# A change to a kernel

A Trainium2 kernel in raw Bass. Each change is traced through the code before it is run; then its result is given, and at the end why.

## The inputs

From the reference program:

~~~python
D_MODEL = 1024
BATCH = 1
SEQ = 512
DEPTH = 1
DEC_BATCH = 8
DEC_SEQ = 1
PAST_LEN = 4096
PAGE_SIZE = 128
D_A = D_MODEL
D_B = D_MODEL
D_C = D_MODEL
K_A = 3
K_B = 31
CHUNK = 128
C_GROUPS = 8
C_HEAD = D_C // C_GROUPS
N_BRANCH = 3
SPLIT_WIDTHS = (D_A, D_A, D_A, D_B, D_B, D_C, D_C, N_BRANCH * D_MODEL)
D_IN_TOTAL = 3 * D_A + 2 * D_B + 2 * D_C + N_BRANCH * D_MODEL
N_EXPERTS = 16
N_EXPERT_GROUPS = 4
EXPERTS_PER_GROUP = N_EXPERTS // N_EXPERT_GROUPS
TOP_K = 2
D_EXPERT = D_MODEL // 2
ALPHA = (2 * DEPTH) ** 0.25
BETA = (8 * DEPTH) ** -0.25
LN_EPS = 1e-5
kernel_name = 'parallel_conv_chunkmlp_moe_decode_step'
_drawn_inputs = setup_inputs
def setup_inputs(seed: int = 0) -> dict:
    key = jax.random.key(seed)
    ks = iter(jax.random.split(key, 40))
    f32 = jnp.float32
    def nrm(shape, scale):
        return jax.random.normal(next(ks), shape, f32) * scale
    return {
        'x_prompt': nrm((BATCH, SEQ, D_MODEL), 1.0),
        'x_sample': nrm((DEC_BATCH, DEC_SEQ, D_MODEL), 1.0),
        'state_conv_a': nrm((DEPTH, DEC_BATCH, K_A - 1, D_A), 1.0),
        'state_conv_b': nrm((DEPTH, DEC_BATCH, K_B - 1, D_B), 1.0),
        'w_in': nrm((DEPTH, D_MODEL, D_IN_TOTAL), D_MODEL ** -0.5),
        'conv_a_w': nrm((DEPTH, K_A, D_A), K_A ** -0.5),
        'w_a_out': nrm((DEPTH, D_A, D_MODEL), BETA * D_A ** -0.5),
        'conv_b_w': nrm((DEPTH, K_B, D_B), K_B ** -0.5),
        'conv_b_bias': nrm((DEPTH, D_B), 0.02),
        'norm_b_g': 1.0 + nrm((DEPTH, D_B), 0.1),
        'norm_b_b': nrm((DEPTH, D_B), 0.02),
        'w_b_out': nrm((DEPTH, D_B, D_MODEL), BETA * D_B ** -0.5),
        'v_norm_g': 1.0 + nrm((DEPTH, D_C), 0.1),
        'v_norm_b': nrm((DEPTH, D_C), 0.02),
        'w_spatial': nrm((DEPTH, C_GROUPS, CHUNK, CHUNK), CHUNK ** -0.5),
        'b_spatial': 1.0 + nrm((DEPTH, C_GROUPS, CHUNK), 0.1),
        'w_c_out': nrm((DEPTH, D_C, D_MODEL), BETA * D_C ** -0.5),
        'w_o': nrm((DEPTH, D_MODEL, D_MODEL), BETA * D_MODEL ** -0.5),
        'ln1_g': 1.0 + nrm((DEPTH, D_MODEL), 0.1),
        'ln1_b': nrm((DEPTH, D_MODEL), 0.02),
        'router_w': nrm((D_MODEL, N_EXPERTS), D_MODEL ** -0.5),
        'router_b': nrm((N_EXPERTS,), 0.01),
        'expert_w_gate': nrm((DEPTH, N_EXPERTS, D_MODEL, D_EXPERT), D_MODEL ** -0.5),
        'expert_w_up': nrm((DEPTH, N_EXPERTS, D_MODEL, D_EXPERT), D_MODEL ** -0.5),
        'expert_w_down': nrm((DEPTH, N_EXPERTS, D_EXPERT, D_MODEL), BETA * D_EXPERT ** -0.5),
        'ln2_g': 1.0 + nrm((DEPTH, D_MODEL), 0.1),
        'ln2_b': nrm((DEPTH, D_MODEL), 0.02),
    }
def setup_inputs(seed=0):
    import zlib
    import numpy as np
    out = dict(_drawn_inputs(seed))
    spreads = {}
    factors = {'norm_b_b': 8.0, 'v_norm_b': 2.778, 'ln2_b': 2.816, 'conv_b_bias': 3.829}
    for name, (base, spread) in spreads.items():
        noise = np.random.default_rng([zlib.crc32(name.encode()), seed]).standard_normal(out[name].shape)
        drawn = base * np.exp(spread * noise) if base else spread * noise
        out[name] = __import__('jax').numpy.asarray(drawn.astype(out[name].dtype))
    for name, factor in factors.items():
        out[name] = (out[name] * factor).astype(out[name].dtype)
    return out
~~~

## The kernel

This version passes the check below. Parts that the changes do not touch are left out, as marked.

~~~python
from contextlib import ExitStack, nullcontext
import concourse.bass as bass
from concourse import mybir
F32 = mybir.dt.float32
F32R = mybir.dt.float32r
BF16 = mybir.dt.bfloat16
I32 = mybir.dt.int32
ALU = mybir.AluOpType
ACT = mybir.ActivationFunctionType
AX = mybir.AxisListType
P = 128
D = 1024
KB = D // P
TP, TS = 512, 8
T = TP + TS
HALF = T // 2
NTB = 5
KA, KC = 3, 31
E, EF = 16, 512
FB = EF // P
GROUPS, PER_GROUP = 4, 4
# ... lines 22 to 25 left out
C = 96
PASSES = -(-T // C)
TURN = [PER_GROUP * (t % GROUPS) + t // GROUPS for t in range(E)]
# ... lines 29 to 50 left out
class Tally:
    def __init__(self, eng, sem, start=0):
        self.eng, self.sem, self.base, self.n, self.var = eng, sem, start, 0, None
    def inc(self, ins):
        ins.then_inc(self.sem, 1)
        self.n += 1
    def value(self, lag=0):
        now = self.base + self.n - lag
        return now if self.var is None else self.var + now
    def wait(self, lag=0):
        self.eng.wait_ge(self.sem, self.value(lag))
    def enter(self, i, per):
        self.outer, self.per, self.var, self.n0 = self.n, per, i * per, self.n
    def leave(self, count):
        assert self.n - self.n0 == self.per, (self.n - self.n0, self.per)
        self.var, self.n = None, self.n0 + self.per * count
def rep(ap, axis, n):
    v = ap.unsqueeze(axis)
    shape = list(v.shape)
    shape[axis] = n
    return v.to_broadcast(shape)
def build(nc, x_prompt, x_sample, state_conv_a, state_conv_b, w_in, conv_a_w, w_a_out, conv_b_w, conv_b_bias,
# ... lines 73 to 76 left out
    y_rows = nc.dram_tensor("y_rows", (PASSES * E * C, D), F32, kind="Internal").ap()
# ... lines 78 to 85 left out
    with ExitStack() as ctx:
# ... lines 87 to 96 left out
        def place(name, where, shape, dt=F32, plus=0):
            return nc.alloc_sbuf_tensor_at(name, shape, dt, offset=at[where] + plus)
        def sb(name, shape, dt=F32):
            size = 1
            for n in shape[1:]:
                size *= n
            region(name, size * (2 if dt == BF16 else 4))
            return place(name, name, shape, dt)
        def sem(name):
            return ctx.enter_context(nc.semaphore(name))
# ... lines 107 to 127 left out
        WB = KB * EF * 4
# ... lines 129 to 135 left out
        y_a = place("y_a", "X_HI", [P, NTB, D])
        h_back = place("h_back", "X_HI", [P, NTB, D], plus=NTB * D * 4)
        ln2_rows = place("ln2_rows", "X_HI", [P, 2, D], plus=2 * NTB * D * 4)
        y_b = place("y_b", "Q_HI", [P, NTB, D])
        CS = D // (P // TS)
        sy_a, sy_b, sh_back = y_a[:, 4, 0:CS], y_b[:, 4, 0:CS], h_back[:, 4, 0:CS]
        sln2 = h_back[:, 4, CS:3 * CS].rearrange("p (i c) -> p i c", i=2)
# ... lines 143 to 151 left out
        ident = sb("ident", [P, P])
# ... lines 153 to 161 left out
        eps_t = sb("eps_t", [P, 2])
# ... lines 163 to 167 left out
        probs, oh1, oh2, t1, t2, posm = (place(f"router{i}", "b_pad", [P, NTB, E], plus=i * NTB * E * 4) for i in range(6))
# ... lines 169 to 172 left out
        s_pair, s_over = sb("s_pair", [P, 2, NTB]), sb("s_over", [P, 2, NTB, PASSES - 1])
        s_pos, s_add = sb("s_pos", [P, 2, NTB]), sb("s_add", [P, 2, NTB])
# ... lines 175 to 181 stand in the diff
                 place("h_tok2", "bs", [P, D]), place("h_tok3", "ws_t", [P, D]), place("h_tok4", "ev0", [TS, D])]
        hs_hi = place("hs_hi", "ev0", [P, 2, KB, C], F32R)
        hs_lo = place("hs_lo", "bs", [P, 2, KB, C], F32R)
# ... lines 185 to 190 stand in the diff
        u = place("u", "ws_t", [C, EF], plus=2016)
        u_hi = place("u_hi", "ev4", [P, FB, C], F32R, plus=C * 4)
# ... lines 193 to 196 left out
        iota = ev[4][:, 0:C]
# ... lines 198 to 203 left out
        r_tok = sb("r_tok", [P, NTB])
        agg = sb("agg", [P, 2, 4])
        assert cursor[0] <= nc.sbuf_usable_end - 64, (cursor[0], nc.sbuf_usable_end)
        pr = [ctx.enter_context(nc.psum_tensor(f"pr{i}", [P, 2, 512], F32)) for i in range(2)]
        work = [ctx.enter_context(nc.psum_tensor(f"work{i}", [P, 2, 512], F32)) for i in range(2)]
# ... lines 209 to 219 left out
        dve_chain = sem("dve_chain")
# ... lines 221 to 243 left out
        states_out = sem("states_out")
        slots_ready = sem("slots_ready")
# ... lines 246 to 258 stand in the diff
                self.onehot_ready, self.ids_mm, self.ids_ready = sem(tag + "onehot"), sem(tag + "ids_mm"), sem(tag + "ids_ready")
                self.gathered = sem(tag + "gathered")
                self.turned, self.hs_hi_ready, self.hs_lo_ready = sem(tag + "turned"), sem(tag + "hs_hi"), sem(tag + "hs_lo")
                self.landed = {k: [sem(tag + f"{k}_in{i}") for i in range(3)] for k in MATRICES}
# ... lines 263 to 267 left out
                self.stored, self.half_stored, self.half_ready = sem(tag + "stored"), sem(tag + "half_stored"), sem(tag + "half_ready")
        first, further = Pass("first_"), Pass("more_")
        block = ctx.enter_context(nc.Block())
        READ = {"rows": (setup_done, 1), "sb0": (setup_done, 2), "sb1": (setup_done, 3),
                "ws0": (setup_done, 4), "meanV": (centred, 1), "varV": (std_ready, 1),
                "meanB": (centred, 2), "varB": (std_ready, 2), "meanX": (x_mean_ready, 1), "biasL": (bias_ready, 2),
                "tailB": (tails_ready, 1), "tailA": (tails_ready, 2), "tailV": (tails_ready, 3)}
# ... lines 275 to 283 left out
        def each_tile(eng, step):
            step(0, 0, 0, lambda d: TURN[d])
            with eng.Fori(0, 2) as i:
                for m in range(1, 7):
                    step(i * 6 + m, m, i * 2, lambda d: i * (TURN[m + d + 6] - TURN[m + d]) + TURN[m + d])
# ... lines 289 to 294 stand in the diff
            return ring[:, RING_AT["last" if last else kind][i]]
        def before_chunk(ps, kind, i, t, last=False):
            if last:
# ... lines 298 to 304 left out
        def _(sp):
# ... lines 306 to 370 left out
                def step(e, m, i2, expert):
                    if m <= 12:
                        reload(ps, m % 3, expert(3), "gate", e + n0)
                        reload(ps, m % 3, expert(3), "up", e + n0)
                    if m == E - 1 and ps is first:
                        sp.wait_ge(ps.done["down"], (E - 1) * CH)
                        load_back()
                    if m:
                        if m <= 13:
                            reload(ps, (m - 1) % 3, expert(2), "down", e + n0 - 1)
                        store(ps, e - 1, e + n0 - 1, row0)
# ... lines 382 to 398 left out
            expert_load(first, 2, TURN[2], "gate")
            expert_load(first, 2, TURN[2], "up")
            sp.wait_ge(first.gathered, 16)
            expert_load(first, 1, TURN[1], "down")
# ... lines 403 to 410 stand in the diff
                sp.wait_ge(ln_in, 16 * 2 * (TS + 1))
                sp.sem_inc(further.stored, 16)
                with sp.Fori(0, PASSES - 1) as q:
                    for s in range(3):
                        for which in MATRICES:
                            expert_load(further, s, TURN[s], which)
                    expert_pass(further, q * (E * C) + E * C, q * E)
                    sp.wait_ge(further.y_ready, q * E + (E + 1))
                    sp.sem_inc(further.stored, 16)
                sp.wait_ge(further.stored, 16 * (E * (PASSES - 1) + 1))
# ... lines 421 to 435 stand in the diff
        @block.gpsimd
        def _(pool):
            chain = Tally(pool, pool_chain)
            pool.sem_inc(w_split, 4)
            chain.inc(pool.memset(ident[:], 0.0))
            chain.wait()
# ... lines 442 to 445 left out
            pool.memset(eps_t[:, 0:1], EPS).then_inc(const_ready, 1)
            def lower(slot, n):
                for h in range(2):
                    k = slice(h * KB // 2, (h + 1) * KB // 2)
                    pool.wait_ge(w_rounded, n * 2 + (h + 1))
                    pool.tensor_tensor(w_lo[:, slot, k], raw[:, slot, k], w_hi[:, slot, k].bitcast(F32), ALU.subtract).then_inc(w_split, 1)
# ... lines 452 to 459 left out
            chain.wait()
# ... lines 461 to 487 left out
                def step(e, m, i2, expert):
                    t = e + n0
                    if m == 0:
                        gather(ps, 1, t + 1)
                    if m <= 13:
                        gather(ps, m, t + 2)
# ... lines 494 to 498 left out
            chain.wait()
            chain.inc(pool.affine_select(out=spread[:], in_=spread[:], compare_op=ALU.is_ge, fill=0.0, base=0,
                                         pattern=[[1, P]], channel_multiplier=-rows_of))
            chain.wait()
# ... lines 503 to 505 left out
            chain.wait()
            chain.inc(pool.affine_select(out=block_mean[:].rearrange("p (s c) -> p s c", c=rows_of), in_=block_mean[:].rearrange("p (s c) -> p s c", c=rows_of),
                                         compare_op=ALU.is_ge, fill=0.0, base=0, pattern=[[-rows_of, TS], [0, rows_of]], channel_multiplier=1))
            chain.wait()
# ... lines 510 to 512 left out
            def fetch(dst, slot, landed, table):
                for b in range(4):
                    pool.indirect_dma_start(out=dst[:, b, :], out_offset=None, in_=table,
                                            in_offset=bass.IndirectOffsetOnAxis(ap=slot[:, b:b + 1], axis=0)).then_inc(landed[b], 16)
            def fetch_samples(dst, which, landed, table):
                pool.indirect_dma_start(out=dst, out_offset=None, in_=table.rearrange("r (c f) -> (r c) f", f=CS),
                                        in_offset=bass.IndirectOffsetOnAxis(ap=s_idx[:, which:which + 1], axis=0)).then_inc(landed[4], 16)
            pool.wait_ge(slots_ready, 3)
# ... lines 521 to 530 stand in the diff
                    expert_pass(further, q * E)
                    pool.wait_ge(further.stored, q * (16 * E) + 16 * (E + 1))
                    pool.wait_ge(further.half_stored, q * 32 + 32)
                pool.wait_ge(y_read, 1)
                fetch(y_a, slot_a, y_a_in, y_rows)
# ... lines 536 to 546 stand in the diff
            def round_w(slot, use, n):
                act.wait_ge(raw_in[slot], use * 16 + 16)
                act.wait_ge(proj_done, n + 1)
                for h in range(2):
                    k = slice(h * KB // 2, (h + 1) * KB // 2)
                    act.activation(w_hi[:, slot, k], raw[:, slot, k], ACT.Copy).then_inc(w_rounded, 1)
# ... lines 553 to 558 left out
            act.activation(x_hi[:, :, TP:T], pr[1][:, 0, 0:KB * TS].rearrange("p (k s) -> p k s", s=TS), ACT.Copy).then_inc(x_rounded, 1)
            for b in range(4):
# ... lines 561 to 563 left out
                act.activation(x_hi[:, :, b * P:(b + 1) * P], x_tile[b][:].rearrange("p h (k t) -> p (h k) t", t=P), ACT.Copy).then_inc(x_rounded, 1)
            act.wait_ge(const_ready, 2)
            act.activation(mean_r[:], mean_w[:], ACT.Copy).then_inc(x_rounded, 1)
# ... lines 567 to 672 left out
            act.activation(r_tok[0:TS, 4:5].unsqueeze(2), tok_sq[0:TS, 4:5, 0:1], ACT.Sqrt, bias=eps_t[0:TS, 0:1]).then_inc(tok_std, 1)
# ... lines 674 to 676 left out
            act.activation(lg[0:E, :].rearrange("p (h t) -> p h t", h=2), pr[0][0:E, :, 0:HALF], ACT.Copy).then_inc(lg_ready, 1)
# ... lines 678 to 681 left out
            def u_in_last(ps, t):
                act.wait_ge(ps.u_turned, t + 1)
                act.activation(u_hi_last[:].rearrange("p f t -> p (f t)"), pr[1][:, 0, 0:FB * C], ACT.Copy).then_inc(ps.u_hi_ready, 1)
            def tokens_in(ps, m, t):
                act.wait_ge(ps.turned, t + 2)
                act.activation(hs_hi[:, m % 2].rearrange("p (h k) t -> p h (k t)", h=2), work[0][:, :, 0:KB // 2 * C], ACT.Copy).then_inc(ps.hs_hi_ready, 1)
            def u_in(ps, t):
                act.wait_ge(ps.u_turned, t + 1)
                act.activation(u_hi[:].rearrange("p f t -> p (f t)"), pr[1][:, 0, 0:FB * C], ACT.Copy).then_inc(ps.u_hi_ready, 1)
            def rows_out(ps, t):
                act.wait_ge(ps.done["down"], t * CH + 2 * CH)
                act.wait_ge(ps.stored, t * 16 + 16)
                act.activation(y_out[:].rearrange("p (h n) -> p h n", h=2), work[1][0:C], ACT.Copy).then_inc(ps.y_ready, 1)
            def last_rows_out(ps, t, q, row0):
                x = E - 1
                for h in range(2):
# ... lines 698 to 703 stand in the diff
                    act.wait_ge(ps.stored, t * 16 + 16)
                    act.sem_inc(ps.y_ready, 1)
            def gate_silu(ps, t):
                act.wait_ge(ps.done["gate"], t * CH + CH)
                act.wait_ge(ps.u_ready, t + 1)
                act.activation(silu[:], pr[0][0:C, 0, :], ACT.Silu).then_inc(ps.silu_ready, 1)
            def expert_pass(ps, n0, uses, q, row0):
# ... lines 711 to 713 left out
                def step(e, m, i2, expert):
                    t, s, last_s, next_s = e + n0, m % 3, (m - 1) % 3, (m + 1) % 3
                    if m == 0:
                        tokens_in(ps, 0, t)
                    rounded_parts(ps, "up", s, i2 + m // 3 + uses[s], t, free=() if m else (0, 1))
                    use = i2 + (m - 1) // 3 + uses[last_s]
                    if m:
                        rounded_parts(ps, "down", last_s, use, t - 1, chunks=(0, 1))
                    gate_silu(ps, t)
                    if m:
                        u_in(ps, t - 1)
                    if m < 15:
                        tokens_in(ps, m + 1, t + 1)
                    if m:
                        rounded_parts(ps, "down", last_s, use, t - 1, chunks=(2, 3))
                    if m < 15:
                        rounded_parts(ps, "gate", next_s, i2 + (m + 1) // 3 + uses[next_s], t + 1)
                    if 0 < m < E - 1:
                        rows_out(ps, t - 1)
# ... lines 733 to 736 left out
                rounded_parts(ps, "down", 0, uses[0] + 5, t, last=True, chunks=(2, 3))
                rows_out(ps, t - 1)
                last_rows_out(ps, t, q, row0)
            act.sem_inc(first.silu_ready, 1)
# ... lines 741 to 771 stand in the diff
            pe.wait_ge(const_ready, 1)
            pe.wait_ge(xs_in, 16)
            for k in range(KB):
                mm = pe.transpose(pr[1][:, 0, k * TS:(k + 1) * TS], xs_tok[:, k * P:(k + 1) * P], ident[0:TS, 0:TS])
# ... lines 776 to 964 left out
            def product(ps, kind, s, t, hi, lo, out, halves, last=False, chunks=range(CH), lo_waits=False):
                k_of = CW // (halves * 512)
                for i in chunks:
                    pe.wait_ge(ps.lo_dve[kind], t * CH + (i + 1))
                    w_lo_i, w_hi_i = chunk(kind, s, i, w_e_lo), rounded(kind, i, last)
                    if lo_waits and i == 0:
                        for kk in range(k_of):
                            cols = slice(kk * 512, (kk + 1) * 512)
# ... lines 973 to 979 left out
                    for kk in range(k_of):
                        k = i * k_of + kk
                        for h in range(halves):
                            cols = slice(kk * 512 * halves + h * 512, kk * 512 * halves + (h + 1) * 512)
                            for x, w in ((hi, w_hi_i), (hi, w_lo_i), (lo, w_hi_i)):
                                mm = pe.matmul(out(h), x[:, k, :], w[:, cols], start=(k == 0 and x is hi and w is w_hi_i),
                                               stop=(k == k_of * CH - 1 and x is lo))
                    mm.then_inc(ps.done[kind], 1)
            def down(ps, s, t, chunks=range(CH)):
                if 0 in chunks:
# ... lines 990 to 998 stand in the diff
                        cols = slice(h * 512, (h + 1) * 512)
                        w_lo_k, w_hi_k = chunk("down", 0, k, w_e_lo), rounded("down", k, True)
                        for x, w in ((u_hi_last, w_hi_k), (u_hi_last, w_lo_k), (u_lo_last, w_hi_k)):
                            mm = pe.matmul(work[0][0:C, h, :], x[:, k, :], w[:, cols], start=(k == 0 and x is u_hi_last and w is w_hi_k),
                                           stop=(k == CH - 1 and x is u_lo_last))
                    mm.then_inc(ps.done["down"], 2)
# ... lines 1005 to 1009 left out
            def expert_pass(ps, n0):
# ... lines 1011 to 1017 left out
                def step(e, m, i2, expert):
                    t, s = e + n0, m % 3
                    x_hi_t, x_lo_t = hs_hi[:, m % 2], hs_lo[:, m % 2]
                    if m:
                        pe.wait_ge(ps.hs_lo_ready, t + 1)
                    else:
                        pe.wait_ge(ps.hs_hi_ready, t + 1)
                    pe.wait_ge(ps.silu_ready, t + 1)
                    product(ps, "gate", s, t, x_hi_t, x_lo_t, lambda h: pr[0][0:C, 0, :], 1, lo_waits=m == 0)
                    if m <= 13:
                        find_ids(ps, t + 2)
                    if m:
                        turn_u(ps, t - 1)
                    if m < 15:
                        turn(ps, t + 1)
                    product(ps, "up", s, t, x_hi_t, x_lo_t, lambda h: pr[0][0:C, 1, :], 1)
                    if 0 < m < E - 1:
                        down(ps, (m - 1) % 3, t - 1)
                each_tile(pe, step)
                t = n0 + (E - 1)
                down(ps, (E - 2) % 3, t - 1, chunks=(0, 1))
# ... lines 1039 to 1054 stand in the diff
                with pe.Fori(0, PASSES - 1) as q:
# ... lines 1056 to 1068 stand in the diff
            last = [chain]
            def do(ins, tally=chain):
                tally.inc(ins)
                last[0] = tally
            def settle():
                last[0].wait()
# ... lines 1075 to 1080 left out
            to_logits, to_mb, to_count, to_slots = (Tally(dve, s) for s in (logits_ready, mb_ready, count_ready, slots_ready))
            to_var, to_fin = (Tally(dve, s) for s in (var_ready, fin_ready))
# ... lines 1083 to 1159 left out
            def centre(name, z):
                dve.wait_ge(round_done, DONE[name])
                for h in range(2):
                    part = z[:, :, h * HALF:(h + 1) * HALF]
# ... lines 1164 to 1258 left out
            def centre_weights(k):
                part, col_k = wo[k // 4][:, k % 4, :], w_mean[:, k:k + 1]
# ... lines 1261 to 1305 left out
            def step(ins, tally=chain):
                do(ins, tally)
                settle()
# ... lines 1309 to 1377 left out
            def tokens_low(ps, m, t):
                dve.wait_ge(ps.hs_hi_ready, t + 1)
                part = lambda x: x[:, m % 2].rearrange("p (h k) t -> p h (k t)", h=2)
# ... lines 1381 to 1393 left out
            def expert_pass(ps, n0):
# ... lines 1395 to 1403 left out
                def step(e, m, i2, expert):
                    t, s, last_s = e + n0, m % 3, (m - 1) % 3
                    if m == 0:
                        tokens_low(ps, 0, t)
                    low_parts(ps, "up", s, t, (0, 1))
                    if m <= 13:
                        mark(ps, expert(2))
                    low_parts(ps, "up", s, t, (2, 3))
                    if m:
                        low_parts(ps, "down", last_s, t - 1, (0, 1))
                    if m <= 13:
                        take_ids(ps, m, t + 2)
                    if m:
                        u_low(ps, t - 1)
                    if m < 15:
                        tokens_low(ps, m + 1, t + 1)
                    if m:
                        low_parts(ps, "down", last_s, t - 1, (2, 3))
                    if m < 15:
                        low_parts(ps, "gate", (m + 1) % 3, t + 1, (0, 1))
                    gated_product(ps, t)
                    if m < 15:
                        low_parts(ps, "gate", (m + 1) % 3, t + 1, (2, 3))
                    if ps is first and m == 13:
                        find_slots()
                    if ps is first and m == 14:
                        order_slots()
                each_tile(dve, step)
                t = n0 + (E - 1)
                low_parts(ps, "down", 0, t, (0, 1), last=True)
                u_low_last(ps, t)
# ... lines 1435 to 1440 stand in the diff
                step(dve.tensor_tensor(probs[:], oh1[:], pos[:], ALU.mult))
# ... lines 1442 to 1453 left out
            def order_slots():
# ... lines 1455 to 1466 left out
                own = id_cols[0:TS, 0, 1:2]
                do(dve.tensor_tensor(s_own[:, 1:2], s_t[0:TS, 4:5], own, ALU.subtract))
                do(dve.tensor_tensor(s_own[:, 2:3], s_ps[0:TS, 4:5], own, ALU.subtract))
                do(dve.tensor_copy(s_own[:, 3:4], s_wa[0:TS, 4:5]))
# ... lines 1471 to 1546 stand in the diff
_OUTS = [(1, 512, 1024), (8, 1, 1024), (1, 1, 2, 1024), (1, 1, 30, 1024), (1, 8, 2, 1024), (1, 8, 30, 1024), (1, 8, 1, 1024)]
# ... lines 1548 to 1563 left out
~~~

## The check

Each version is built for the chip and then run in the instruction-level simulator with its race detector on. The run must end, and the outputs must be finite and agree with the reference within bounds. A version can fail by a data race, a semaphore race, a deadlock, NaN or inf, wrong values, a read of memory that it has not written, or a refusal by the build. The simulator fills memory that was never written with NaN and refuses most reads of bytes that still belong to an earlier tile. The race detector takes semaphore waits and drains, with what follows from them, as order. Queue order serves between TensorE's matmuls and transposes, except in the row-tile case below; on another engine it does not order a compute instruction's write after an earlier compute instruction's read, whatever the distance. It also counts as data races, when nothing orders them, two engines on one PSUM bank and 32-partition quadrant, reads included; two matmuls from different row tiles of one tiling mode into one bank and quadrant; and two Pool instructions in which different Q7 cores both read or both write the same 16 partitions, the cores being counted from each operand's start partition. A wait on an engine's compute instruction covers its earlier compute instructions. Most reads of SBUF or PSUM bytes last written under another tensor's name are refused, padding included.

## Change 1, to the kernel above

~~~diff
--- before.py
+++ after.py
@@ -175,7 +175,7 @@
         s_own, s_spread, s_idx = sb("s_own", [TS, 5]), sb("s_spread", [P, 5]), sb("s_idx", [P, 3], I32)
         s_agg = sb("s_agg", [P, 4])
         s_max, s_sum, s_w1, s_w2, s_ps, s_t = (sb(f"s{i}", [P, NTB]) for i in range(6))
-        slot_a, slot_b, slot_early = (sb(n, [P, NTB], I32) for n in ("slot_a", "slot_b", "slot_early"))
+        slot_a, slot_b, slot_early, slot_ready = (sb(n, [P, NTB], I32) for n in ("slot_a", "slot_b", "slot_early", "slot_ready"))
         ids = sb("ids", [C, 2], I32)
         count_i = sb("count_i", [P, 1], I32)
         h_tok = [place("h_tok0", "tail_b", [P, D]), place("h_tok1", "RING", [P, D], plus=5 * D * 4),
@@ -185,6 +185,11 @@
         silu = place("silu", "ev3", [C, EF])
         hs = place("hs", "tail_b", [C, D])
         y_last = place("y_last", "tail_b", [C, D])
+        y_last_hi = place("y_last_hi", "Q_HI", [C, D], F32R, plus=2 * WB)
+        y_last_lo = place("y_last_lo", "Q_HI", [C, D], F32R, plus=2 * WB + D * 4)
+        share_tok = place("share_tok", "Q_HI", [P, 4, C], plus=NTB * D * 4)
+        share_hi = place("share_hi", "Q_HI", [C, 4 * P], F32R, plus=NTB * D * 4 + 4 * C * 4)
+        share_lo = place("share_lo", "Q_HI", [C, 4 * P], F32R, plus=NTB * D * 4 + 4 * C * 4 + 4 * P * 4)
         block_mean = place("block_mean", "acc_a", [P, P], plus=960)
         spread = place("spread", "acc_a", [TS, P], plus=960 + P * 4)
         y_out = place("y_out", "b_pad", [C, D], plus=6 * NTB * E * 4)
@@ -246,13 +251,14 @@
         back_in = sem("back_in")
         lg_ready = sem("lg_ready")
         begun = sem("begun")
+        added = sem("added")
         more_posm = sem("more_posm")
         y_a_in, y_b_in = [sem(f"y_a_in{b}") for b in range(NTB)], [sem(f"y_b_in{b}") for b in range(NTB)]
         partial_ready = sem("partial_ready")
         y_read = sem("y_read")
         var_ready, std2_ready, fin_ready = (sem(n) for n in ("var_ready", "std2_ready", "fin_ready"))
         fin_out = [sem("fin_out0"), sem("fin_out1")]
-        ln_in, sample_mm, sample_dve, sample_act = sem("ln_in"), sem("sample_mm"), sem("sample_dve"), sem("sample_act")
+        ln_in, end_mm, end_dve, end_act = sem("ln_in"), sem("end_mm"), sem("end_dve"), sem("end_act")
         MATRICES = ("gate", "up", "down")
         class Pass:
             def __init__(self, tag):
@@ -289,6 +295,9 @@
             for e in (13, 14, 15):
                 step(e, e, 0, lambda d: TURN[e + d])
         x_tile = (pr[0], pr[1], work[0], work[1])
+        z_tile = (pr[0], work[1], pr[1], work[0])
+        wide = lambda t: t.rearrange("p (h n) -> p h n", h=2)
+        sz_in, sz = pr[0][:, 0, CS:2 * CS], pr[0][:, 0, 0:CS]
         def chunk(kind, slot, i, of=w_e):
             return of[kind][slot][:, i * CW:(i + 1) * CW]
         def rounded(kind, i, last=False):
@@ -403,8 +412,18 @@
             expert_load(first, 2, TURN[2], "down")
             sp.sem_inc(first.stored, 16)
             expert_pass(first, 0, 0)
+            def results_out():
+                for b in range(2):
+                    sp.wait_ge(added, b + 1)
+                    sp.dma_start(y_prompt[0, b * P:(b + 1) * P, :], y_b[:, b, :]).then_inc(fin_out[0], 16)
+                sp.wait_ge(fin_ready, 1)
+                sp.dma_start(y_sample[:, 0, :].rearrange("s (c f) -> (s c) f", f=CS), sy_a).then_inc(fin_out[0], 16)
+                sp.wait_ge(added, 3)
+                sp.dma_start(y_prompt[0, 2 * P:3 * P, :], y_b[:, 2, :]).then_inc(fin_out[0], 16)
             n_max = further_passes(sp)
-            with sp.If(n_max > C):
+            with sp.If(n_max < C + 1):
+                results_out()
+            with sp.Else():
                 sp.wait_ge(first.stored, 16 * E)
                 sp.wait_ge(first.half_stored, 32)
                 sp.wait_ge(partial_ready, NTB)
@@ -421,15 +440,8 @@
                 sp.wait_ge(further.half_stored, 32 * (PASSES - 1))
                 load_back()
                 sp.sem_inc(y_read, 1)
-            with sp.Else():
-                sp.nop()
-            for i, b in enumerate((0, 1, 2, 4, 3)):
-                sp.wait_ge(fin_ready, i + 1)
-                if b < 4:
-                    sp.dma_start(y_prompt[0, b * P:(b + 1) * P, :], y_a[:, b, :]).then_inc(fin_out[i % 2], 16)
-                else:
-                    sp.dma_start(y_sample[:, 0, :].rearrange("s (c f) -> (s c) f", f=CS), sy_a).then_inc(fin_out[i % 2], 16)
-            sp.wait_ge(fin_out[0], 48)
+                results_out()
+            sp.wait_ge(fin_out[0], 64)
             sp.wait_ge(fin_out[1], 32)
             sp.wait_ge(tails_out, 80)
             sp.wait_ge(states_out, 32)
@@ -521,10 +533,21 @@
             pool.wait_ge(first.stored, 16 * (EARLY + 1))
             pool.wait_ge(first.done["down"], (E - 1) * CH)
             fetch(y_a, slot_early, y_a_in, y_rows[0:EARLY * C, :])
-            pool.wait_ge(sample_dve, 2)
+            pool.wait_ge(end_dve, 2)
             fetch_samples(sy_a, 0, y_a_in, y_rows[0:EARLY * C, :])
+            def shifted():
+                for b in range(3):
+                    pool.wait_ge(std2_ready, (5, 8, 11)[b])
+                    pool.tensor_tensor(y_b[:, b, :], y_a[:, b, :], ln2_rows[:, 1, :], ALU.add).then_inc(added, 1)
             n_max = further_passes(pool)
-            with pool.If(n_max > C):
+            with pool.If(n_max < C + 1):
+                pool.wait_ge(slots_ready, 4)
+                pool.wait_ge(first.stored, 16 * E)
+                fetch(y_b, slot_ready, y_b_in, y_rows[0:(E - 1) * C, :])
+                pool.wait_ge(first.half_stored, 32)
+                fetch_samples(sy_b, 2, y_b_in, y_rows[0:E * C, :])
+                shifted()
+            with pool.Else():
                 pool.wait_ge(first.stored, 16 * E)
                 pool.wait_ge(first.half_stored, 32)
                 with pool.Fori(0, PASSES - 1) as q:
@@ -536,11 +559,7 @@
                 fetch_samples(sy_a, 1, y_a_in, y_rows)
                 fetch(y_b, slot_b, y_b_in, y_rows)
                 fetch_samples(sy_b, 2, y_b_in, y_rows)
-            with pool.Else():
-                pool.wait_ge(first.stored, 16 * E)
-                pool.wait_ge(first.half_stored, 32)
-                fetch(y_b, slot_b, y_b_in, y_rows[0:E * C, :])
-                fetch_samples(sy_b, 2, y_b_in, y_rows[0:E * C, :])
+                shifted()
         @block.scalar
         def _(act):
             act.sem_inc(evacuated, 2)
@@ -698,6 +717,11 @@
                     cols = slice(h * D // 2, (h + 1) * D // 2)
                     act.wait_ge(ps.done["down"], t * CH + CH + 2 * (h + 1))
                     act.activation(y_last[:, cols], work[0][0:C, h, :], ACT.Copy).then_inc(ps.half_ready, 1)
+                    if ps is first:
+                        if h == 0:
+                            act.wait_ge(end_mm, 2)
+                            act.activation(share_hi[:], pr[1][0:C, 1, :], ACT.Copy).then_inc(end_act, 1)
+                        act.activation(y_last_hi[:, cols], work[0][0:C, h, :], ACT.Copy).then_inc(end_act, 1)
                     act.wait_ge(ps.half_ready, q * 2 + (h + 1))
                     act.dma_start(y_rows[bass.ds(x * C + row0, C), cols], y_last[:, cols]).then_inc(ps.half_stored, 16)
                 if ps is further:
@@ -741,31 +765,45 @@
             act.sem_inc(first.y_ready, 1)
             act.wait_ge(h_stored, 16 * NTB)
             expert_pass(first, 0, (0, 0, 0), 0, 0)
+            def deviation(b):
+                s = b % 2
+                act.wait_ge(var_ready, (1, 2, 4, 6)[b])
+                act.activation(wide(y_b[:, b, :]), z_tile[b][:], ACT.Square, bias=agg[:, s, 1:2],
+                               accum_out=agg[:, s, 2:3]).then_inc(std2_ready, 1)
+                act.wait_ge(std2_ready, (1, 3, 6, 9)[b])
+                act.activation(agg[:, s, 3:4], agg[:, s, 2:3], ACT.Sqrt, scale=1.0 / D, bias=eps_t[:, 1:2]).then_inc(std2_ready, 1)
+            def scaled(b):
+                act.wait_ge(var_ready, (3, 5, 7)[b])
+                act.activation(y_a[:, b, :], y_a[:, b, :], ACT.Copy, scale=agg[:, b % 2, 3:4]).then_inc(std2_ready, 1)
+            def normalised():
+                deviation(0)
+                deviation(1)
+                scaled(0)
+                act.activation(sz_in, sy_a, ACT.Copy).then_inc(end_act, 1)
+                deviation(2)
+                scaled(1)
+                act.wait_ge(end_mm, 7)
+                act.activation(s_agg[:, 1:2], pr[0][:, 0, 2 * CS:2 * CS + 1], ACT.Copy, scale=-1.0).then_inc(end_act, 1)
+                act.wait_ge(end_act, 5)
+                act.activation(sy_b, sz, ACT.Square, bias=s_agg[:, 1:2], accum_out=s_agg[:, 2:3]).then_inc(end_act, 1)
+                act.wait_ge(end_mm, 8)
+                act.activation(s_agg[:, 3:4], pr[0][:, 0, 2 * CS + 2:2 * CS + 3], ACT.Sqrt, bias=eps_t[:, 1:2]).then_inc(end_act, 1)
+                deviation(3)
+                scaled(2)
+                for h in range(2):
+                    act.wait_ge(fin_ready, 2 + h)
+                    cols = slice(h * D // 2, (h + 1) * D // 2)
+                    act.dma_start(y_prompt[0, 3 * P:4 * P, cols], y_a[:, 3, cols]).then_inc(fin_out[1], 16)
+            act.activation(r_tok[0:1, 0:1], eps_t[0:1, 0:1], ACT.Sqrt)
             n_max = further_passes(act)
-            with act.If(n_max > C):
+            with act.If(n_max < C + 1):
+                normalised()
+            with act.Else():
                 act.sem_inc(further.silu_ready, 1)
                 act.sem_inc(further.y_ready, 1)
                 with act.Fori(0, PASSES - 1) as q:
                     expert_pass(further, q * E, (q * 6, q * 5, q * 5), q, q * (E * C) + E * C)
-                act.nop()
-            with act.Else():
-                act.nop()
-            def deviation(b):
-                s = b % 2
-                act.wait_ge(var_ready, b + 1)
-                act.activation(pr[0][:], y_a[:, b, :].rearrange("p (h n) -> p h n", h=2), ACT.Square, bias=agg[:, s, 1:2],
-                               accum_out=agg[:, s, 2:3]).then_inc(std2_ready, 1)
-                act.wait_ge(std2_ready, 2 * b + 1)
-                act.activation(agg[:, s, 3:4], agg[:, s, 2:3], ACT.Sqrt, scale=1.0 / D, bias=eps_t[:, 1:2]).then_inc(std2_ready, 1)
-            for b in range(3):
-                deviation(b)
-            act.wait_ge(sample_mm, 2)
-            act.activation(s_agg[:, 1:2], pr[1][:, 1, 16:17], ACT.Copy, scale=-1.0).then_inc(sample_act, 1)
-            act.wait_ge(sample_act, 1)
-            act.activation(sy_b, sy_a, ACT.Square, bias=s_agg[:, 1:2], accum_out=s_agg[:, 2:3]).then_inc(sample_act, 1)
-            act.wait_ge(sample_mm, 3)
-            act.activation(s_agg[:, 3:4], pr[1][:, 1, 18:19], ACT.Sqrt, bias=eps_t[:, 1:2]).then_inc(sample_act, 1)
-            deviation(3)
+                normalised()
         @block.tensor
         def _(pe):
             pe.sem_inc(proj_done, 2)
@@ -990,9 +1028,9 @@
                     pe.wait_ge(ps.u_lo_ready, t + 1)
                     pe.wait_ge(ps.y_ready, t + 1)
                 product(ps, "down", s, t, u_hi, u_lo, lambda h: work[1][0:C, h, :], 2, chunks=chunks)
-            def down_last(ps, t):
+            def down_last(ps, t, h):
                 pe.wait_ge(ps.u_lo_ready, t + 1)
-                for h in range(2):
+                if True:
                     for k in range(CH):
                         if h == 0:
                             pe.wait_ge(ps.lo_dve["down"], t * CH + (k + 1))
@@ -1039,16 +1077,48 @@
                 turn_u(ps, t)
                 if ps is first:
                     pe.wait_ge(const_ready, 6)
-                    pe.wait_ge(sample_dve, 1)
-                    pe.matmul(pr[1][:, 1, 8:13], spread[:], s_own[:], start=True, stop=True).then_inc(sample_mm, 1)
+                    pe.wait_ge(end_dve, 1)
+                    pe.matmul(pr[1][:, 1, 8:13], spread[:], s_own[:], start=True, stop=True).then_inc(end_mm, 1)
                 down(ps, (E - 2) % 3, t - 1, chunks=(2, 3))
-                down_last(ps, t)
+                down_last(ps, t, 0)
+                if ps is first:
+                    pe.wait_ge(end_dve, 3)
+                    for b in range(4):
+                        mm = pe.transpose(pr[1][0:C, 1, b * P:(b + 1) * P], share_tok[:, b, :], ident[:])
+                    mm.then_inc(end_mm, 1)
+                down_last(ps, t, 1)
+                if ps is first:
+                    share_last()
+            def share_last():
+                def part(b, h):
+                    n = slice(b * P, (b + 1) * P)
+                    cols = slice(h * D // 2, (h + 1) * D // 2)
+                    pe.matmul(z_tile[b][:, h, :], ident[:], y_a[:, b, cols], start=True, stop=False)
+                    for w, y in ((share_hi, y_last_hi), (share_lo, y_last_hi), (share_hi, y_last_lo)):
+                        mm = pe.matmul(z_tile[b][:, h, :], w[:, n], y[:, cols], start=False, stop=y is y_last_lo)
+                    return mm
+                pe.wait_ge(end_dve, 5)
+                pe.wait_ge(partial_ready, 1)
+                part(0, 0)
+                pe.wait_ge(end_dve, 6)
+                part(0, 1).then_inc(end_mm, 1)
+                for b in (1, 2, 3):
+                    pe.wait_ge(partial_ready, b + 1)
+                    part(b, 0)
+                    part(b, 1).then_inc(end_mm, 1)
             pe.sem_inc(first.turned, 1)
             pe.sem_inc(first.done["down"], CH)
             pe.wait_ge(h_tok_ready, NTB)
             expert_pass(first, 0)
+            def sample_means():
+                pe.wait_ge(end_dve, 7)
+                pe.matmul(pr[0][:, 0, 2 * CS:2 * CS + 1], block_mean[:], s_agg[:, 0:1], start=True, stop=True).then_inc(end_mm, 1)
+                pe.wait_ge(end_act, 6)
+                pe.matmul(pr[0][:, 0, 2 * CS + 2:2 * CS + 3], block_mean[:], s_agg[:, 2:3], start=True, stop=True).then_inc(end_mm, 1)
             n_max = further_passes(pe)
-            with pe.If(n_max > C):
+            with pe.If(n_max < C + 1):
+                sample_means()
+            with pe.Else():
                 pe.sem_inc(further.turned, 1)
                 pe.sem_inc(further.done["down"], CH)
                 pe.wait_ge(first.half_ready, 2)
@@ -1056,13 +1126,7 @@
                     expert_pass(further, q * E)
                     pe.wait_ge(further.y_ready, q * E + (E + 1))
                     pe.nop()
-                pe.nop()
-            with pe.Else():
-                pe.nop()
-            pe.wait_ge(sample_dve, 3)
-            pe.matmul(pr[1][:, 1, 16:17], block_mean[:], s_agg[:, 0:1], start=True, stop=True).then_inc(sample_mm, 1)
-            pe.wait_ge(sample_act, 2)
-            pe.matmul(pr[1][:, 1, 18:19], block_mean[:], s_agg[:, 2:3], start=True, stop=True).then_inc(sample_mm, 1)
+                sample_means()
         @block.vector
         def _(dve):
             chain = Tally(dve, dve_chain)
@@ -1435,6 +1499,8 @@
                 low_parts(ps, "down", 0, t, (2, 3), last=True)
                 if ps is first:
                     spread_samples()
+                    share_marks()
+                    partials(16)
             s_wa, s_wb = s_max, s_sum
             def find_slots():
                 do(dve.tensor_tensor(t2[:], oh1[:], e_off[:], ALU.mult))
@@ -1471,76 +1537,130 @@
                 do(dve.tensor_copy(s_own[:, 4:5], s_wb[0:TS, 4:5]))
                 step(dve.tensor_scalar(s_pos[:, 0, :], s_t[:], float(EARLY * C - 1), None, ALU.min))
                 do(dve.tensor_copy(slot_early[:], s_pos[:, 0, :]), to_slots)
-                do(dve.tensor_tensor(s_own[:, 0:1], s_pos[0:TS, 0, 4:5], own, ALU.subtract), Tally(dve, sample_dve, 0))
+                do(dve.tensor_tensor(s_own[:, 0:1], s_pos[0:TS, 0, 4:5], own, ALU.subtract), Tally(dve, end_dve, 0))
                 last[0] = chain
             def spread_samples():
                 last[0] = chain
-                dve.wait_ge(sample_mm, 1)
+                dve.wait_ge(end_mm, 1)
                 step(dve.tensor_copy(s_spread[:], pr[1][:, 1, 8:13]))
                 dve.scalar_tensor_tensor(s_idx[:], s_spread[:, 0:3], float(P // TS), id_cols[:, 0, 1:2].to_broadcast([P, 3]), ALU.mult,
-                                         ALU.add).then_inc(sample_dve, 1)
-            def partials(landed):
+                                         ALU.add).then_inc(end_dve, 1)
+            s_wm = s_w2
+            def share_marks():
+                to_end = Tally(dve, end_dve, 2)
                 last[0] = chain
-                for b in range(4):
-                    dve.wait_ge(y_a_in[b], landed)
-                    a = y_a[:, b, :]
-                    dve.scalar_tensor_tensor(a, a, s_wa[:, b:b + 1], h_back[:, b, :], ALU.mult, ALU.add).then_inc(partial_ready, 1)
+                do(dve.tensor_tensor(share_tok[:], rep(iota, 1, 4), posm[:, 0:4, TURN[E - 1]:TURN[E - 1] + 1].to_broadcast([P, 4, C]), ALU.is_equal))
+                do(dve.tensor_scalar(s_w1[:], s_ps[:], float((E - 1) * C), None, ALU.is_ge))
+                step(dve.tensor_tensor(s_pos[:, 0, :], s_t[:], s_ps[:], ALU.subtract))
+                do(dve.tensor_tensor(share_tok[:], share_tok[:], rep(s_wb[:, 0:4], 2, C), ALU.mult), to_end)
+                last[0] = chain
+                do(dve.tensor_tensor(s_wm[:], s_wb[:], s_w1[:], ALU.mult))
+                step(dve.tensor_tensor(s_pos[:, 0, :], s_pos[:, 0, :], s_w1[:], ALU.mult))
+                do(dve.tensor_tensor(s_wm[:], s_wb[:], s_wm[:], ALU.subtract))
+                step(dve.tensor_tensor(s_pos[:, 0, :], s_pos[:, 0, :], s_ps[:], ALU.add))
+                do(dve.tensor_copy(slot_ready[:], s_pos[:, 0, :]), to_slots)
+                last[0] = chain
+            def partial(b, landed):
+                dve.wait_ge(y_a_in[b], landed)
+                dve.scalar_tensor_tensor(wide(y_a[:, b, :]) if landed == 16 else z_tile[b][:], wide(y_a[:, b, :]), s_wa[:, b:b + 1], wide(h_back[:, b, :]), ALU.mult,
+                                         ALU.add).then_inc(partial_ready, 1)
+            def sample_partial(landed):
                 dve.wait_ge(y_a_in[4], landed)
                 dve.scalar_tensor_tensor(sy_a, sy_a, s_spread[:, 3:4], sh_back, ALU.mult, ALU.add).then_inc(partial_ready, 1)
+            def share_low(h):
+                cols = slice(h * D // 2, (h + 1) * D // 2)
+                dve.wait_ge(end_act, 2 + h)
+                dve.tensor_tensor(y_last_lo[:, cols], work[0][0:C, h, :], y_last_hi[:, cols].bitcast(F32), ALU.subtract).then_inc(end_dve, 1)
+            def partials(landed):
+                dve.wait_ge(back_in, 32)
+                partial(0, landed)
+                dve.wait_ge(end_act, 1)
+                dve.tensor_tensor(share_lo[:], pr[1][0:C, 1, :], share_hi[:].bitcast(F32), ALU.subtract).then_inc(end_dve, 1)
+                share_low(0)
+                partial(1, landed)
+                share_low(1)
+                partial(2, landed)
+            def partials_late():
+                partial(3, 16)
+                sample_partial(16)
+            def partials_again():
+                for b in range(4):
+                    partial(b, 32)
+                sample_partial(32)
+                do(dve.tensor_copy(s_wm[:], s_wb[:]))
+                settle()
+            def results(late_partials=None):
+                def summed_up(b):
+                    s = b % 2
+                    dve.wait_ge(y_b_in[b], 16)
+                    dve.wait_ge(end_mm, b + 3)
+                    step(dve.scalar_tensor_tensor(z_tile[b][:], wide(y_b[:, b, :]), s_wm[:, b:b + 1], z_tile[b][:], ALU.mult, ALU.add,
+                                                  accum_out=agg[:, s, 0:1]))
+                    do(dve.tensor_scalar(agg[:, s, 1:2], agg[:, s, 0:1], -1.0 / D, None, ALU.mult), to_var)
+                def normalise(b):
+                    s = b % 2
+                    to_var.wait(0 if b == 3 else 1)
+                    out = z_tile[3][:] if b == 3 else wide(y_a[:, b, :])
+                    dve.wait_ge(std2_ready, (1, 3, 6, 9)[b])
+                    do(dve.scalar_tensor_tensor(out, z_tile[b][:], agg[:, s, 1:2], wide(ln2_rows[:, 0, :]), ALU.add, ALU.mult))
+                    dve.wait_ge(std2_ready, (2, 4, 7, 10)[b])
+                    chain.wait()
+                    if b < 3:
+                        do(dve.reciprocal(agg[:, s, 3:4], agg[:, s, 3:4]), to_var)
+                        return
+                    do(dve.reciprocal(agg[:, s, 3:4], agg[:, s, 3:4]))
+                    settle()
+                    for h in range(2):
+                        cols = slice(h * D // 2, (h + 1) * D // 2)
+                        do(dve.scalar_tensor_tensor(y_a[:, 3, cols], z_tile[3][:, h, :], agg[:, s, 3:4], ln2_rows[:, 1, cols], ALU.mult,
+                                                    ALU.add), to_fin)
+                last[0] = chain
+                summed_up(0)
+                if late_partials:
+                    late_partials()
+                summed_up(1)
+                normalise(0)
+                summed_up(2)
+                normalise(1)
+                dve.wait_ge(y_b_in[4], 16)
+                dve.wait_ge(end_act, 4)
+                dve.wait_ge(partial_ready, NTB)
+                do(dve.scalar_tensor_tensor(sz, sy_b, s_spread[:, 4:5], sz_in, ALU.mult, ALU.add, accum_out=s_agg[:, 0:1]), Tally(dve, end_dve, 6))
+                last[0] = chain
+                summed_up(3)
+                normalise(2)
+                dve.wait_ge(end_act, 6)
+                do(dve.scalar_tensor_tensor(sz, sz, s_agg[:, 1:2], sln2[:, 0, :], ALU.add, ALU.mult))
+                dve.wait_ge(end_act, 7)
+                do(dve.reciprocal(s_agg[:, 3:4], s_agg[:, 3:4]))
+                settle()
+                do(dve.scalar_tensor_tensor(sy_a, sz, s_agg[:, 3:4], sln2[:, 1, :], ALU.mult, ALU.add), to_fin)
+                last[0] = chain
+                normalise(3)
             dve.sem_inc(first.ids_ready, 1)
             dve.sem_inc(first.u_ready, 1)
             dve.wait_ge(const_ready, 5)
             expert_pass(first, 0)
-            dve.wait_ge(back_in, 32)
-            partials(16)
+            counts = (chain.n, to_var.n, to_fin.n, to_slots.n)
             n_max = further_passes(dve)
-            with dve.If(n_max > C):
+            with dve.If(n_max < C + 1):
+                dve.wait_ge(ln_in, 16 * 2 * (TS + 1))
+                results(partials_late)
+            chain.n, to_var.n, to_fin.n, to_slots.n = counts
+            with dve.Else():
                 dve.sem_inc(further.ids_ready, 1)
                 dve.sem_inc(further.u_ready, 1)
+                partials_late()
                 dve.wait_ge(first.half_ready, 2)
                 with dve.Fori(0, PASSES - 1) as q:
                     dve.tensor_scalar(posm[:], posm[:], -float(C), None, ALU.add).then_inc(more_posm, 1)
                     dve.wait_ge(more_posm, q + 1)
                     expert_pass(further, q * E)
                 dve.wait_ge(back_in, 64)
-                partials(32)
+                partials_again()
                 dve.wait_ge(partial_ready, 2 * NTB)
                 dve.wait_ge(ln_in, 2 * 16 * 2 * (TS + 1))
-            with dve.Else():
-                dve.wait_ge(partial_ready, NTB)
-                dve.wait_ge(ln_in, 16 * 2 * (TS + 1))
-            def summed_up(b):
-                s = b % 2
-                dve.wait_ge(y_b_in[b], 16)
-                step(dve.scalar_tensor_tensor(y_a[:, b, :], y_b[:, b, :], s_wb[:, b:b + 1], y_a[:, b, :], ALU.mult, ALU.add,
-                                              accum_out=agg[:, s, 0:1]))
-                do(dve.tensor_scalar(agg[:, s, 1:2], agg[:, s, 0:1], -1.0 / D, None, ALU.mult), to_var)
-            def normalise(b):
-                s = b % 2
-                to_var.wait(0 if b == 3 else 1)
-                do(dve.scalar_tensor_tensor(y_b[:, b, :], y_a[:, b, :], agg[:, s, 1:2], ln2_rows[:, 0, :], ALU.add, ALU.mult))
-                dve.wait_ge(std2_ready, 2 * b + 2)
-                do(dve.reciprocal(agg[:, s, 3:4], agg[:, s, 3:4]))
-                settle()
-                do(dve.scalar_tensor_tensor(y_a[:, b, :], y_b[:, b, :], agg[:, s, 3:4], ln2_rows[:, 1, :], ALU.mult, ALU.add), to_fin)
-            last[0] = chain
-            summed_up(0)
-            summed_up(1)
-            normalise(0)
-            summed_up(2)
-            normalise(1)
-            dve.wait_ge(y_b_in[4], 16)
-            do(dve.scalar_tensor_tensor(sy_a, sy_b, s_spread[:, 4:5], sy_a, ALU.mult, ALU.add, accum_out=s_agg[:, 0:1]), Tally(dve, sample_dve, 2))
-            last[0] = chain
-            summed_up(3)
-            normalise(2)
-            dve.wait_ge(sample_act, 2)
-            do(dve.scalar_tensor_tensor(sy_b, sy_a, s_agg[:, 1:2], sln2[:, 0, :], ALU.add, ALU.mult))
-            dve.wait_ge(sample_act, 3)
-            do(dve.reciprocal(s_agg[:, 3:4], s_agg[:, 3:4]))
-            settle()
-            do(dve.scalar_tensor_tensor(sy_a, sy_b, s_agg[:, 3:4], sln2[:, 1, :], ALU.mult, ALU.add), to_fin)
-            normalise(3)
+                results()
 _INS = ['x_prompt', 'x_sample', 'state_conv_a', 'state_conv_b', 'w_in', 'conv_a_w', 'w_a_out', 'conv_b_w', 'conv_b_bias',
         'norm_b_g', 'norm_b_b', 'w_b_out', 'v_norm_g', 'v_norm_b', 'w_spatial', 'b_spatial', 'w_c_out', 'w_o', 'ln1_g', 'ln1_b',
         'router_w', 'router_b', 'expert_w_gate', 'expert_w_up', 'expert_w_down', 'ln2_g', 'ln2_b']
~~~

### Trace

1. Hunks in order.
- Adds `slot_ready` (int32).
- Places `y_last_hi/lo` at Q_HI+2·WB, and `share_tok/hi/lo` behind `y_b`.
- Adds semaphore `added`; renames `sample_*` to `end_mm/end_dve/end_act`.
- Adds `z_tile = (pr[0], work[1], pr[1], work[0])`, and `sz`, `sz_in` in `pr[0]` bank 0.
- SP: `results_out` inside both branches; `fin_out[0]` target 64.
- Pool: `shifted`; early fetch by `slot_ready`.
- ACT: `share_hi`, `y_last_hi`, `normalised`, one Sqrt into `r_tok` with no semaphore.
- PE: `down_last` split by h, four transposes into `pr[1]` bank 1, `share_last`, `sample_means`.
- DVE: `share_marks`, `partials`, `results`.

2. Branch. T=520 tokens with top-2 give 1040/16 = 65 rows per expert on average, against C=96. The branch `n_max < C + 1` is the likely one and is traced here.

3. Semaphore numbering.
- `end_dve`: 1 `s_own`, 2 `s_idx`, 3 `share_tok`, 4 `share_lo`, 5 and 6 `share_low`, 7 `sz`.
- `end_mm`: 1 spread, 2 transposes, 3–6 z tiles 0–3, 7 and 8 means.
- `end_act`: 1 `share_hi`, 2 and 3 `y_last_hi`, 4 `sz_in`, 5 mean, 6 Square, 7 Sqrt.
- `var_ready`: sum0=1, sum1=2, norm0=3, sum2=4, norm1=5, sum3=6, norm2=7. This matches `(1, 2, 4, 6)` and `(3, 5, 7)`.
- `std2_ready`: dev0=1,2; dev1=3,4; scaled0=5; dev2=6,7; scaled1=8; dev3=9,10; scaled2=11. This matches `(1, 3, 6, 9)`, `(2, 4, 7, 10)` and `(5, 8, 11)`.
- `fin_out[0]`: four DMAs, 64. `fin_out[1]`: two DMAs, 32.
- `fin_ready`: sample=1, halves=2,3. `slots_ready`: the passing wait is 3, and the new copy makes 4.
Each semaphore has one incrementing engine. The counts agree.

4. Deadlock? DVE `partial(0)` needs the Pool fetch, which waits `done["down"] >= (E-1)*CH` = 60. With base CH=4, expert t ends at 4t+8, so 60 is expert 13. `share_low(0)` waits `end_act` 2, which needs `done["down"]` ≥ 66 and `end_mm` 2. The transposes need only `end_dve` 3, issued earlier. `part(3)` waits `partial_ready` 4, given by `partials_late` after `summed_up(0)`, which needs only `end_mm` 3. No cycle forms.

5. Space and aliasing in Q_HI. WB = 8·512·4 = 16384. `y_b` spans 0–20480. `share_tok` spans 20480–22016, `share_hi` 22016–24064, `share_lo` 24064–26112. `y_last_hi` spans 32768–36864 and `y_last_lo` 36864–40960. These are disjoint. What else lives in Q_HI (the WB spacing suggests expert weight slots) is in left-out lines, so whether `share_tok` and the earlier `y_b` fetch overwrite live weights cannot be traced.

6. `pr[1]` bank 1. The transposes overwrite columns 8:13, which `spread_samples` reads first; PE waits `end_dve` 3, which follows that read. ACT reads the bank for `share_hi` (`end_act` 1), and DVE waits `end_act` 1 before its own read. `part(2)` writes `pr[1]` after `end_dve` 6, which covers `share_lo` and through it ACT's read. Closed.

7. `work[0]` banks. ACT reads bank 0 twice (`y_last`, `y_last_hi`), then DVE reads after `end_act` 2. Bank 1 likewise after `end_act` 3. PE's `down_last(ps, t, 1)` writes bank 1 while bank 0 is read, a different bank. `part(3)` comes after `end_dve` 6. Closed.

8. `work[1]` as `z_tile[1]`. Its last reader is `rows_out(ps, t - 1)` on ACT, issued before `y_last_hi`; the chain `end_act` 3 → `end_dve` 6 → PE covers it. `pr[0]` readers `gate_silu` and `gated_product` precede `end_act` 2 and `end_dve` 5.

9. `sz_in` write on ACT into `pr[0]` bank 0. The preceding `scaled(0)` waits `var_ready` 3, the reciprocal of `normalise(0)`, which follows DVE's read of `z_tile[0]`. ACT's own earlier read in `deviation(0)` is covered by `act.wait_ge(std2_ready, 1)`. The read of `sy_a` needs `sample_partial`, which precedes `var_ready` 2 on DVE. Closed. Later accesses to the bank alternate: DVE `sz` after `end_act` 4; PE after `end_dve` 7; ACT after `end_mm` 7; then PE's second matmul and DVE.

10. That last pair: do two engines meet on one bank? DVE: `dve.wait_ge(end_act, 6)` then `scalar_tensor_tensor(sz, sz, s_agg[:, 1:2], sln2[:, 0, :], ...)`, reading and writing `pr[0][:, 0, 0:CS]`, with CS = 1024/16 = 64, on all 128 partitions. PE: `pe.wait_ge(end_act, 6)` then `pe.matmul(pr[0][:, 0, 2 * CS + 2:2 * CS + 3], block_mean[:], ...)`, column 130 of the same bank, 128 partitions. Both are released by the same increment. PE's other wait is `end_dve` 7, the earlier `sz` write, which does not cover this DVE instruction. DVE's highest `end_mm` wait is `b + 3` = 6. Its other knowledge of PE comes through ACT: `end_act` 6 carries `end_mm` 7, and `normalise(2)` waits `std2_ready` 6 and 7 from `deviation(2)`, issued before any wait on `end_mm` 8. `end_act` 7, which carries `end_mm` 8, is waited only after this instruction. Nothing orders the two. In the old code the DVE step worked on `sy_a`/`sy_b` in SBUF, so no shared bank existed. The Trainium skill, "PSUM — Partial Sum Buffer", states that two engines on one bank and quadrant collide even at disjoint columns. The check counts this as a data race.

11. The same DVE instruction against ACT's `act.activation(s_agg[:, 3:4], pr[0][:, 0, 2 * CS + 2:...], ACT.Sqrt)`: ACT waits `end_mm` 8 only, which does not follow the DVE instruction. A second unordered pair on that bank.

12. The added Sqrt into `r_tok[0:1, 0:1]`. It follows ACT's expert pass, whose waits on DVE-dependent semaphores lie far after the LN1 use of `r_tok`; the readers themselves are left out. `eps_t[:, 0:1]` is written by the Pool memset.

13. Build legality. Each DVE instruction has at most one PSUM tensor input: `summed_up` reads `y_b` and `z_tile`, `share_lo` reads `pr[1]` and SBUF, the `sz` steps read one. PSUM writes are fp32. Pool's `shifted` uses SBUF only. `share_hi/lo` and `y_last_hi/lo` are written as F32R. Matmul outputs are at most 512 columns; the K=96 operands start at partition 0. How the builder treats fp32 and float32r matmuls in one group, the Trainium skill does not say.

14. `agg` reuse. `summed_up(2)` rewrites `agg[:, 0, 0:2]` after `normalise(0)` waited `std2_ready` 2 and `chain.wait()`. `deviation(2)` rewrites `agg[:, 0, 3:4]` after `scaled(0)` read it; `act.wait_ge(std2_ready, 6)` covers 5. `deviation(3)` waits 9, covering 8. Pool's write of `y_b[:, b]` follows ACT's Square there via 5, 8, 11. Closed.

15. Weighing. Counts, deadlock and operand rules close on the printed lines. Steps 10 and 11 show accesses to `pr[0]` bank 0 that are unordered on every schedule and in both branches, since `results`, `normalised` and `sample_means` are shared. The untraced Q_HI overlap of step 5 could only come earlier as a race or stale read. The forecast is a data race by PSUM bank conflict between the DVE `sz` update and PE's second mean matmul.

Verdict before the run: it fails with a data race (chance of passing: 7 in 100).

### Result

The version failed with a data race.

~~~text
PsumBankConflict: PSUM bank conflict (core 0): DVE READ(pr0) and the earlier PE WRITE(pr0) both use PSUM bank 0, partitions 0-31, and nothing orders them: the earlier instruction is PE instruction #7176 and engine DVE is only synchronized with PE instructions through #7175.
Prior Instruction I-7257 :  PE Matmult wait:S[end_act]>=6 out=[dt.float32@pr0_set+130:[[1024, 128], [1, 1]]] in=[dt.float32@s_agg_146_set+2:[[4, 128], [1, 1]], dt.float32@block_mean_174_set:[[128, 128], [1, 128]]] start_tensor_calc=True stop_tensor_calc=True tile_size=(128, 128) tile_position=(0, 0)  update:S[end_mm]++1
Current Instruction I-10266 : DVE TensorScalarPtr wait:S[end_act]>=6 out=[dt.float32@pr0_set:[[1024, 128], [1, 64]]] in=[dt.float32@pr0_set:[[1024, 128], [1, 64]], dt.float32@s_agg_146_set+1:[[4, 128], [1, 1]], dt.float32@h_back_94_set+4160:[[5120, 128], [1, 64]]] op0=AluOpType.add reverse0=False op1=AluOpType.mult reverse1=False apply_transpose=False is_tensor_scalar_addr=False is_scalar_tensor_tensor=True is_tensor_tensor_scan=False negate_second_output=False  update:S[dve_chain]++1
~~~

## Trying a fix

Steps 10 and 11 found this. PE #7176 is the second mean matmul into `pr0_set+130`; the DVE `TensorScalarPtr` is the first in-place `sz` update. Both wait only for `end_act` 6. Waiting for 7 before that update orders DVE after `end_mm` 8 and after ACT's Sqrt read.

~~~diff
--- before.py
+++ after.py
@@ -1630,7 +1630,6 @@
                 summed_up(3)
                 normalise(2)
-                dve.wait_ge(end_act, 6)
+                dve.wait_ge(end_act, 7)
                 do(dve.scalar_tensor_tensor(sz, sz, s_agg[:, 1:2], sln2[:, 0, :], ALU.add, ALU.mult))
-                dve.wait_ge(end_act, 7)
                 do(dve.reciprocal(s_agg[:, 3:4], s_agg[:, 3:4]))
                 settle()
~~~

ACT raises `end_act` to 7 after waiting for `end_mm` 8, so one wait closes both pairs on the bank. No cycle appears: ACT and PE need only `end_dve` 7 to get there, which DVE has already issued, and `deviation(3)` comes later. No count changes. The remaining risk is a fault in the last tile, the output copies or the values that the stop hid; the printed waits there agree. Chance of passing: 85 in 100.

The patched version passed the check.

The run confirms that one wait for `end_act` 7 cures the fault; it was not run on a chip. DVE gives up the overlap of the `sz` update with the matmul and Sqrt. "need only `end_dve` 7" leaves out the waits between ACT and PE, `end_mm` 7 and `end_act` 6, and ACT's `var_ready` 5, which DVE raises before `end_dve` 7; none of them closes a cycle. In the Else branch, SP's loads likely need `end_mm` 6, if left-out weight slots overlap `y_last_hi`.

## Why change 1 failed

Two engines may use one PSUM bank and quadrant only in an order that waits or drains give, whatever the columns. The change put both the sample sum `sz` and the means into bank 0 of `pr[0]`. Before it, that DVE step worked on `sy_a` and `sy_b` in SBUF and needed no such order.

A chip could be harmed too, if the accesses coincide (not run): the Trainium skill, "PSUM — Partial Sum Buffer", states that such an overlap raises `PSUM_COLLISION`, mostly gives colliding readers wrong data and mostly drops a VectorE or ScalarE write that collides with a TensorE write.

The trace in hindsight. The forecast was right, and step 10 decided it; step 11's second pair was reported by no run. Step 13 left open how the builder treats fp32 and float32r matmuls in one group; the version was built and ran. Step 4's "needs only `end_mm` 3" is false, since `summed_up(0)` also waits `y_b_in[0]`, but that wait closes no cycle. Step 12 guessed at left-out readers of `r_tok`, step 4 inferred CH=4, and step 5 left Q_HI untraced. The patched version keeps those lines and passed, so these doubts close in the simulator for the branch that ran, and for no other.

To carry over. When a change moves a working buffer from SBUF into a PSUM bank that other engines use, list every access to that bank and check each cross-engine pair that shares a quadrant for order. Two engines waiting on the same semaphore value are not ordered with each other by those waits.
